# A change to a kernel

A Trainium2 kernel in raw Bass. Each change is traced through the code before it is run; then its result is given, and at the end why.

## The inputs

From the reference program:

~~~python
D_MODEL = 1024
BATCH = 1
SEQ = 512
DEPTH = 2
DEC_BATCH = 8
DEC_SEQ = 4
PAST_LEN = 2048
PAGE_SIZE = 128
N_MIXERS = 2
N_LRU_LAYERS = (DEPTH + 1) // 2
N_SWA_LAYERS = DEPTH // 2
D_RNN = D_MODEL
LRU_BLOCKS = 8
LRU_BLOCK = D_RNN // LRU_BLOCKS
CONV_W = 4
LRU_C = 8.0
N_HEADS = 16
HEAD_DIM = 64
N_KV_HEADS = 2
GROUP = N_HEADS // N_KV_HEADS
WINDOW = 128
BLK = WINDOW
QKV_DIM = (N_HEADS + 2 * N_KV_HEADS) * HEAD_DIM
D_FF = 4 * D_MODEL
ALPHA = (2.0 * DEPTH) ** 0.25
BETA = (8.0 * DEPTH) ** -0.25
LN_EPS = 1e-5
kernel_name = 'hybrid_rglru_swa_sink_decoder_step'
~~~

The reference program's inputs, by name, type and shape:

~~~text
x_prompt: float32 [1, 512, 1024]
x_sample: float32 [8, 4, 1024]
state_lru_h: float32 [1, 8, 1024]
state_lru_conv: float32 [1, 8, 3, 1024]
cache_swa_k: float32 [1, 8, 128, 2, 64]
cache_swa_v: float32 [1, 8, 128, 2, 64]
lru_w_x: float32 [1, 1024, 1024]
lru_b_x: float32 [1, 1024]
lru_w_y: float32 [1, 1024, 1024]
lru_b_y: float32 [1, 1024]
lru_conv_w: float32 [1, 4, 1024]
lru_conv_b: float32 [1, 1024]
lru_w_ga: float32 [1, 8, 128, 128]
lru_b_ga: float32 [1, 8, 128]
lru_w_gi: float32 [1, 8, 128, 128]
lru_b_gi: float32 [1, 8, 128]
lru_lam: float32 [1, 1024]
lru_w_out: float32 [1, 1024, 1024]
lru_b_out: float32 [1, 1024]
swa_w_qkv: float32 [1, 1024, 1280]
swa_b_qkv: float32 [1, 1280]
swa_sinks: float32 [1, 16]
swa_w_o: float32 [1, 1024, 1024]
swa_b_o: float32 [1, 1024]
mlp_w_up: float32 [2, 1024, 4096]
mlp_w_down: float32 [2, 4096, 1024]
ln1_g: float32 [2, 1024]
ln1_b: float32 [2, 1024]
ln2_g: float32 [2, 1024]
ln2_b: float32 [2, 1024]
~~~

## The kernel

This version passes the check below. Parts that the changes do not touch are left out, as marked.

~~~python
import numpy as np
import concourse.bass as bass
from concourse import mybir
from contextlib import ExitStack
F32 = mybir.dt.float32
F32R = mybir.dt.float32r
ALU = mybir.AluOpType
ACT = mybir.ActivationFunctionType
AX = mybir.AxisListType
D = 1024
SEQ, DEC_B, DEC_T = 512, 8, 4
NS = DEC_B * DEC_T
TOK = SEQ + NS
KT = D // 128
DFF = 4 * D
CHUNKS = DFF // 512
WIN = 128
NB = SEQ // WIN
NKV, GRP, HD = 2, 8, 64
CONV = 4
ALPHA = float(4.0 ** 0.25)
EPS = 1e-5
NEG = -1.0e30
HALF = [(0, 256), (256, TOK - 256)]
HW = TOK - 256
VEC = {}
_at = 0
for _name, _cols in [("b_y", KT), ("b_x", KT), ("conv_w", CONV * KT), ("conv_b", KT), ("b_ga", KT), ("b_gi", KT),
                     ("lam", KT), ("b_out", KT), ("b_o", KT), ("ln_g", 4 * KT), ("ln_b", 4 * KT), ("b_qkv", KT + 2),
                     ("h0", KT * DEC_B), ("conv_state", KT * DEC_B * (CONV - 1)), ("sinks", 16), ("sink_rows", 4),
                     ("mask", 2 * WIN), ("mask_rows", 2 * (WIN + NS)), ("ident", 128)]:
    VEC[_name] = (_at, _cols)
    _at += _cols
NVEC = _at
def step_width(T):
    return WIN + NS if T == 16 else (WIN if T < 4 else 2 * WIN)
def tile_pos(L, h, m):
    return 16 * L + 8 * h + m
TILES = (0, 1, 2, 4, 5, 6, 3, 7, 8, 12, 9, 16, 13, 10, 14, 11, 15)
DEC = TILES.index(16)
PROBS = 3
SPAN = 260
STAGES = 4
WARM = 13
SLOTS = 8
BANKS = 8
def build(nc, xp_t, xs_t, vec, w_y, w_x, w_ga, w_gi, w_out, w_qkv, w_o, w_up, w_down,
          ck_t, cache_k, cache_v, y_t, small, k_p, v_p, k_s, v_s):
    ctx = ExitStack()
    with ctx:
        top = [nc.sbuf_base]
        def place(name, shape, dt, at=None):
            size = int(np.prod(shape[1:])) * 4
            if at is None:
                at = (top[0] + 31) // 32 * 32
                top[0] = at + size
            t = nc.alloc_sbuf_tensor_at(name, shape, dt, offset=at)
            t_at[name] = at
            return t
        t_at = {}
        w_hi = place("w_hi", [128, SLOTS, 1024], F32R)
        w_lo = place("w_lo", [128, SLOTS, 1024], F32R)
        stage = place("stage", [128, STAGES, 1024], F32)
        x_hi = place("x_hi", [128, KT, TOK], F32R)
        x_lo = place("x_lo", [128, KT, TOK], F32R)
        m_hi = place("m_hi", [128, KT, TOK], F32R)
        m_lo = place("m_lo", [128, KT, TOK], F32R)
        acc = place("acc", [128, KT, TOK], F32)
        vecs = place("vecs", [128, NVEC], F32)
        gate_hi = place("gate_hi", [128, 2, 512], F32R)
        gate_lo = place("gate_lo", [128, 2, 512], F32R)
        xc_hi = place("xc_hi", [128, 2, HW], F32R)
        xc_lo = place("xc_lo", [128, 2, HW], F32R)
        top[0] = t_at["gate_hi"] + 8 * HW * 4 + 4096
        ones = place("ones", [128, 128], F32)
        dv = place("dv", [128, 12, KT], F32)
        tiny = place("tiny", [128, 8, KT], F32)
        out_small = place("out_small", [128, KT, 9 * 4], F32)
        z = place("z", [128, 2, 2, HW], F32)
        sq = place("sq", [128, 2, HW], F32)
        th_r = place("th_r", [128, 2, HW], F32)
        xc_at = place("xc_even", [128, 2, HW], F32)
        th_g = place("th_g", [128, 2, HW], F32)
        decay = place("decay", [128, 2, HW], F32)
        u = place("u", [128, 2, 3 + 256], F32)
        us = place("us", [128, 2, DEC_B, 3 + DEC_T], F32)
        sums = [[place("sum_a", [128, HW], F32, t_at["z"]), place("sumsq_a", [128, HW], F32, t_at["z"] + 4 * HW)],
                [place("sum_b", [128, HW], F32), place("sumsq_b", [128, HW], F32)]]
        sqt = place("sqt", [128, 2, HW], F32, t_at["sq"])
        xc = [xc_at, place("xc_odd", [128, 2, HW], F32, t_at["sum_b"])]
        mean = place("mean", [128, HW], F32, t_at["th_r"])
        rstd = place("rstd", [128, HW], F32, t_at["th_r"] + 4 * HW)
        msq = place("msq", [128, HW], F32, t_at["decay"])
        relu = place("relu", [128, 2, HW], F32, t_at["xc_even"])
        h_sq = place("h_sq", [128, 2, HW], F32, t_at["th_g"])
        h11 = place("h11", [128, 2, 256], F32, t_at["xc_even"])
        h12 = place("h12", [128, 2, 256], F32, t_at["th_g"])
        h21 = place("h21", [128, 2, HW], F32, t_at["u"])
        h22 = place("h22", [128, 2, HW], F32, t_at["decay"])
        raw_a = place("raw_a", [128, 4, HW], F32, t_at["z"])
        raw_b = place("raw_b", [128, 4, HW], F32, t_at["sq"])
        s3_lo = place("s3_lo", [128, 4, HW], F32R, t_at["z"])
        s3_hi = place("s3_hi", [128, 4, HW], F32R, t_at["sq"])
        assert top[0] <= nc.sbuf_usable_end, (top[0], nc.sbuf_usable_end)
        m_half = 4 * TOK * 4
        s1_hi = place("s1_hi", [128, 4, HW], F32R, t_at["m_hi"] + m_half)
        s1_lo = place("s1_lo", [128, 4, HW], F32R, t_at["m_lo"] + m_half)
        s4_hi = place("s4_hi", [128, 4, 256], F32R, t_at["m_hi"] + m_half + 4 * HW * 4)
        s4_lo = place("s4_lo", [128, 4, 256], F32R, t_at["m_lo"] + m_half + 4 * HW * 4)
        s2_hi = place("s2_hi", [128, 4, HW], F32R, t_at["gate_hi"])
        s2_lo = place("s2_lo", [128, 4, HW], F32R, t_at["gate_hi"] + 4 * HW * 4)
        t1_raw = place("t1_raw", [128, 1024], F32, t_at["gate_hi"] + 8 * HW * 4)
        kc_t = place("kc_t", [128, DEC_B, WIN], F32, t_at["m_hi"] + m_half)
        vc = place("vc", [128, DEC_B, WIN], F32, t_at["m_hi"] + m_half + 4096)
        v_t = place("v_t", [128, TOK], F32, t_at["m_lo"] + m_half)
        k_t = place("k_t", [128, TOK], F32, t_at["m_lo"] + m_half + 4 * TOK)
        v_tok = place("v_tok", [128, NB, 128], F32, t_at["m_lo"] + m_half + 8 * TOK)
        k_tok = place("k_tok", [128, 128], F32, t_at["m_lo"] + m_half + 8 * TOK + 2048)
        kv_new = place("kv_new", [NS, 2, 128], F32, t_at["m_lo"] + m_half + 8 * TOK + 2560)
        q_a = place("q_a", [128, 4, SEQ], F32, t_at["m_hi"])
        q_b = place("q_b", [128, 4, SEQ], F32, t_at["m_lo"])
        probs = place("probs", [128, PROBS, 4, SPAN], F32, t_at["sq"])
        sqt_late = place("sqt_late", [128, 2, HW], F32, t_at["z"] + 8 * HW)
        probs_t = place("probs_t", [128, 2, 2, 512], F32, t_at["gate_hi"])
        stat = place("stat", [128, 4, 8, 4], F32, t_at["xc_lo"])
        rows16 = place("rows16", [128, 2, 2, HD], F32, t_at["xc_lo"] + 512)
        fin = place("fin", [96, 12], F32, t_at["u"])
        diag = place("diag", [96, 3, 96], F32, t_at["u"] + 64)
        q_s = place("q_s", [128, DEC_B, KT, DEC_T], F32, t_at["xc_hi"])
        assert t_at["sq"] + PROBS * 16 * SPAN <= t_at["sum_b"]
        def q_tile(i):
            return (q_a if i < 4 else q_b)[:, i % 4, :]
        bank = ctx.enter_context(nc.psum_tensor("bank", [128, BANKS, 512], F32))
        def sem(name):
            return ctx.enter_context(nc.semaphore(name))
        s_vec = sem("vec_loaded")
        s_xa = [sem(f"x_half_a_loaded_{k}") for k in range(4)]
        s_xb = sem("x_half_b_loaded")
        s_arrived = [sem(f"slab_arrived_{i}") for i in range(STAGES)]
        s_whi, s_wlo = sem("slab_hi_done"), sem("slab_lo_done")
        s_unit = sem("unit_done")
        s_evA, s_evV = sem("read_by_scalar"), sem("read_by_vector")
        s_xhi, s_xlo, s_res0 = sem("x_hi_done"), sem("x_lo_done"), sem("residual_ready")
        s_const = sem("constants_ready")
        s_sp, s_spe = sem("softplus_in"), sem("softplus_exp")
        s_dv = sem("derived_ready")
        s_halo, s_conv = sem("halo_ready"), sem("conv_done")
        s_xchi, s_xclo = sem("xc_hi_done"), sem("xc_lo_done")
        s_root, s_gated = sem("root_ready"), sem("gated_ready")
        s_scan, s_p = sem("scan_done"), sem("product_ready")
        s_phi, s_plo = sem("product_hi_done"), sem("product_lo_done")
        s_gelu = sem("last_gelu_done")
        s_sqt, s_s1, s_s2 = sem("square_ready"), sem("sum_added"), sem("square_added")
        s_var, s_std = sem("variance_ready"), sem("deviation_ready")
        s_xhat, s_y, s_ylo, s_res = sem("normed"), sem("y_ready"), sem("y_lo_done"), sem("residual_done")
        s_yout = [sem("y_out_even"), sem("y_out_odd")]
        s_hhi, s_hsq, s_hlo = sem("hidden_hi"), sem("hidden_sq"), sem("hidden_lo")
        s_tsum = sem("weight_sum_ready")
        s_ssum = sem("token_sum_ready")
        s_scaled = sem("residual_scaled")
        s_shi, s_slo = sem("token_sum_hi_done"), sem("token_sum_lo_done")
        s_cache = sem("cache_loaded")
        s_tok = sem("token_major_transposed")
        s_tokc = sem("token_major_copied")
        s_sc, s_sm, s_max = sem("scores_done"), sem("scores_masked"), sem("max_ready")
        s_exp, s_den, s_nrm = sem("exp_done"), sem("denominators_ready"), sem("probs_normed")
        s_pt, s_pt_read = sem("probs_transposed"), sem("probs_t_copied")
        s_pv, s_ohi, s_olo = sem("values_done"), sem("mixed_hi"), sem("mixed_lo")
        s_rows, s_rowsc = sem("decode_rows_done"), sem("decode_rows_copied")
        s_fin, s_finsq, s_finvar = sem("final_sums_done"), sem("final_mean_squared"), sem("final_variance_ready")
        s_finstd, s_diag, s_finroot = sem("final_deviation_ready"), sem("diagonal_ready"), sem("final_root_spread")
        s_yfin = sem("y_out_vector")
        s_out, s_kept, s_kv_kept = sem("trunk_written"), sem("states_written"), sem("new_keys_values_written")
        s_seqA, s_seqV, s_seqP = sem("scalar_order"), sem("vector_order"), sem("pool_order")
        block = ctx.enter_context(nc.Block())
        def psum(l, c, p, t):
            n = chunk_unit(l, c, {P1: 6, P6: 6, P7: 6, P4: 6, P5: 4, P3: 4, P2: 2}[p])
            return bank[:, (n + t) % BANKS, :]
        def V(name, a=0, n=1):
            at = VEC[name][0]
            return vecs[:, at + a:at + a + n]
        reader = []
        mark = {}
        special = {}
        def plan(name, who, banks=()):
            mark[name] = len(reader)
            for k, b in enumerate(banks):
                special[len(reader) + k] = b
            reader.extend(who)
        def bank_of(n):
            return special[n] if n in special else n % BANKS
        def used_before(n):
            return max(k for k in range(n) if bank_of(k) == bank_of(n))
        for s in range(8):
            plan(("x", s), "AA")
            if s:
                plan(("gate", s - 1), "AAAA")
            plan(("y", s), "AA")
        plan(("gate", 7), "AAAA")
        def ahead(L):
            return 2 if L == 0 else 1
        def plan_tiles(name, L, banks=()):
            plan((name, L, 0), "V" * 8, banks)
            plan((name, L, 1, 0), "V" * ahead(L))
            plan(("ln", L, 0), "AV")
            plan((name, L, 1, 1), "V" * (8 - ahead(L)))
        def plan_mlp(l):
            plan(("ln", 2 * l, 1), "AV")
            plan(("first", l), "A" * 4 + "V" * 8 + "A" * 4 + "V" * 8)
            plan(("loop", l), ("AA-VAAAA-V-V---A" + "V" * 16) * (CHUNKS - 2))
            plan(("last", l), "A" * 4 + "V" * 8 + "A")
            plan(("ln", 2 * l + 1, 0), "AV")
            plan(("last_rest", l), "A" * 3 + "V" * 8)
# ... lines 214 to 478 left out
        def _(act):
# ... lines 480 to 818 left out
            def exponentials(o):
                w = step_width(TILES[o])
                act.wait_ge(s_max, o + 1)
                for e in range(4):
                    pr = probs[:, o % PROBS, e, 0:w + 1]
# ... lines 824 to 891 left out
        def _(dve):
# ... lines 893 to 926 left out
            def token_sums_12(l):
                hi, lo = halves(0)
                dve.wait_ge(s_y, 8 * (4 * l + 1) + 8)
                vt.tensor_tensor(raw_a[:, :, :], acc[:, 0:4, 256:TOK], acc[:, 4:8, 256:TOK], ALU.add).then_inc(s_ssum, 1)
# ... lines 931 to 945 left out
            def token_sum_4(l):
# ... lines 947 to 949 left out
                vt.tensor_tensor(raw_b[:, :, 0:256], raw_b[:, :, 0:256], lo, ALU.add).then_inc(s_ssum, 1)
# ... lines 951 to 979 left out
            def derive_series():
                dve.wait_ge(s_spe, 1)
                ordered(vt.tensor_scalar(zz, e, 2.0, None, ALU.add))
# ... lines 983 to 986 left out
                ordered(vt.scalar_tensor_tensor(f, f, 1.0 / 13, z2, ALU.add, ALU.mult))
            def derive():
                for k in (11, 9, 7, 5, 3):
                    ordered(vt.scalar_tensor_tensor(f, f, 1.0 / k, z2, ALU.add, ALU.mult))
                ordered(vt.scalar_tensor_tensor(f, f, 1.0, zz, ALU.add, ALU.mult))
                ordered(vt.tensor_scalar(f, f, 2.0, None, ALU.mult))
                ordered(vt.tensor_scalar(tiny[:, 0, :], tiny[:, 0, :], 0.0, None, ALU.max))
                ordered(vt.tensor_tensor(f, f, tiny[:, 0, :], ALU.add))
# ... lines 995 to 1009 left out
            def gated(s):
                _, n = HALF[s % 2]
                dve.wait_ge(s_evA, read_by(mark[("gate", s)] + 4, "A"))
                vt.scalar_tensor_tensor(th_g[:, :, :n], th_g[:, :, :n], 1.0, xc[s % 2][:, :, :n], ALU.add, ALU.mult)\
                    .then_inc(s_gated, 1)
            def recur(s):
# ... lines 1016 to 1019 left out
                ordered(vt.scalar_tensor_tensor(th_r[:, :, :n], decay[:, :, :n], 1.0, th_r[:, :, :n],
                                                ALU.add, ALU.mult))
                ordered(vt.scalar_tensor_tensor(th_g[:, :, :n], th_r[:, :, :n], 0.5, th_g[:, :, :n],
                                                ALU.mult, ALU.mult))
                if h == 1:
# ... lines 1025 to 1028 left out
                    ordered(vt.tensor_tensor(th_g[:, :, first], th_g[:, :, first], t3, ALU.add))
                    ordered(vt.memset(decay[:, :, first], 0.0))
                for t in range(2):
                    m = 2 * p + t
                    init = 0.0 if h == 0 else out_small[:, m, 0:1]
                    ins = vt.tensor_tensor_scan(th_r[:, t, :n], decay[:, t, :n], th_g[:, t, :n], init,
                                                ALU.mult, ALU.add)
# ... lines 1036 to 1065 left out
            for s in range(8):
# ... lines 1067 to 1076 left out
                for k in range(CONV):
                    for t in range(2):
# ... lines 1079 to 1081 left out
                        if k == 0:
                            ins = vt.tensor_scalar(xp, u[:, t, 0:256], wk, V("conv_b", m), ALU.mult, ALU.add)
                        else:
                            ins = vt.scalar_tensor_tensor(xp, u[:, t, k:k + 256], wk, xp, ALU.mult, ALU.add)
                        if h == 1:
# ... lines 1087 to 1089 left out
                            if k == 0:
                                ins = vt.tensor_scalar(xs, us[:, t, :, 0:DEC_T], wk, V("conv_b", m), ALU.mult, ALU.add)
                            else:
                                ins = vt.scalar_tensor_tensor(xs, us[:, t, :, k:k + DEC_T], wk, xs, ALU.mult, ALU.add)
# ... lines 1094 to 1126 left out
            def tile_done(L, h, m, src, n_read):
# ... lines 1128 to 1130 left out
                vt.tensor_tensor(acc[:, m, c0:c0 + n], src[:, :n], acc[:, m, c0:c0 + n], ALU.add)\
# ... lines 1132 to 1141 left out
                else:
                    vt.tensor_tensor(s1[:, :n], acc[:, m, c0:c0 + n], s1[:, :n], ALU.add).then_inc(s_s1, 1)
            def norm_stats(L, h):
# ... lines 1145 to 1151 left out
                vt.tensor_scalar(msq[:, :n], msq[:, :n], 0.0, EPS, ALU.max, ALU.add).then_inc(s_var, 1)
# ... lines 1153 to 1210 left out
            def accumulate(l, c, h, m, i=0):
# ... lines 1212 to 1218 left out
                vt.tensor_tensor(a, bank[:, n0 % BANKS, :n], a, ALU.add).then_inc(s_evV, 1)
            def accumulate_pair(l, h, m):
# ... lines 1221 to 1226 left out
                vt.tensor_tensor(a, bank[:, b0:b0 + 2, :n], a, ALU.add).then_inc(s_evV, 2)
            def combine(l, c, i, at, p, kept, kept_at):
# ... lines 1229 to 1232 left out
                vt.tensor_tensor(kept, both(l, c, p)[:, :, 0:w], kept, ALU.add).then_inc(s_evV, 1)
# ... lines 1234 to 1311 left out
                           after_centre=lambda: (split([j0 + 4, j0 + 5]), up(l, 0), rest()))
                token_sums_12(l)
                token_lo(l, 1, s1_lo[:, :, :], s1_hi[:, :, :], raw_a[:, :, :])
                token_sum_3(l, 0)
                up(l, 4)
                token_sum_3(l, 1)
                up(l, 5)
                token_lo(l, 2, s2_lo[:, :, :], s2_hi[:, :, :], raw_b[:, :, :])
                up(l, 6)
                up(l, 7)
                split_in(l, 1, B11)
                accumulate_pair(l, 1, 0)
                accumulate_pair(l, 1, 2)
                weight_sum(l, 1, T1)
                weight_sum(l, 1, T3)
                weight_sum(l, 1, T2)
                accumulate_pair(l, 1, 4)
                accumulate(l, 0, 1, 6)
                accumulate(l, 0, 1, 7)
                split_in(l, 1, B21)
                split_in(l, 1, T2)
                split_in(l, 1, T1)
                token_sum_4(l)
                weight_sum(l, 1, T4)
                token_lo(l, 3, s4_lo[:, :, :], s4_hi[:, :, :], raw_b[:, :, 0:256])
                chunk_up(l, 1)
                chunk_down(l, 1)
                with dve.Fori(0, CHUNKS - 4) as i:
                    chunk_up(l, 2, i)
                    chunk_down(l, 2, i)
                chunk_up(l, CHUNKS - 2)
                for m in range(KT):
                    accumulate(l, CHUNKS - 2, 0, m)
                    if m >= 4:
                        split([j7 + m - 4])
                for m in range(KT):
                    accumulate(l, CHUNKS - 2, 1, m)
                for q in range(4):
                    for k in ((0, 1), (2,), (3,), ())[q]:
                        split([j7 + 4 + k])
                    up(l, q, CHUNKS - 1)
                for m in range(KT):
                    add_tile("down", L, 0, m)
                up(l, 4, CHUNKS - 1)
                norm_stats(L, 0)
                gj = job_at[("qkv", 0)][0]
                def ups(t):
                    if t == 0:
                        up(l, 6, CHUNKS - 1)
                def tail(t):
                    if t == 0:
                        up(l, 7, CHUNKS - 1)
                        if l == 0:
                            split([gj])
                    if t == 1 or t == 2:
                        add_tile("down", L, 1, 2 * t - 2)
                        add_tile("down", L, 1, 2 * t - 1)
                norm_apply(L, 0, tail, ups,
                           after_centre=lambda: up(l, 5, CHUNKS - 1))
                for m in range(4, KT):
                    add_tile("down", L, 1, m)
                    if l == 0 and m > 4:
                        split([gj + m - 4])
            o1 = job_at[("o", 0, 1)][0]
            split([o1])
            dve.wait_ge(s_res0, 2 * KT)
            add_tile("o", 0, 0, 0)
            add_tile("o", 0, 0, 1)
            split(range(o1 + 1, o1 + 4))
            add_tile("o", 0, 0, 2)
            add_tile("o", 0, 0, 3)
            gated(7)
            recur(7)
            tiles("o", 0, (), next_slabs(("mlp", 0)))
            mlp(0)
            qj = job_at[("qkv", 1)][0]
            split([qj])
            norm_stats(1, 1)
            norm_apply(1, 1, after_centre=lambda: split([qj + 1, qj + 2]), after_root=lambda: split([qj + 3]))
            def mask_max(o):
                T = TILES[o]
                w = step_width(T)
                st = stat[:, o % 4]
                dve.wait_ge(s_sc, o + 1)
                if o >= PROBS:
                    dve.wait_ge(s_pt, o - PROBS + 1)
                sink = V("sinks", 4 * (T % 4), 4) if T < 16 else V("sink_rows", 0, 4)
                seq[0] += 1
                vt.tensor_copy(probs[:, o % PROBS, :, w:w + 1], sink.rearrange("p (e c) -> p e c", c=1))\
                    .then_inc(s_seqV, 1)
                pr = probs[:, o % PROBS, :, 0:w]
                src = bank[:, SCORE[0]:SCORE[0] + 2, :].rearrange("p v (i c) -> p (v i) c", i=2)[:, :, 0:w]
                if T < 16:
                    mk = V("mask", 2 * WIN - w, w).rearrange("p (o c) -> p o c", o=1).broadcast_to([128, 4, w])
                    vt.tensor_tensor(pr, src, mk, ALU.add).then_inc(s_sm, 1)
                else:
                    mk = V("mask_rows", 0, 2 * w).rearrange("p (b c) -> p b c", b=2)
                    for v in range(2):
                        ins = vt.tensor_tensor(pr[:, 2 * v:2 * v + 2, :], src[:, 2 * v:2 * v + 2, :], mk, ALU.add)
                        if v == 0:
                            seq[0] += 1
                            ins.then_inc(s_seqV, 1)
                    ins.then_inc(s_sm, 1)
                dve.wait_ge(s_sm, o + 1)
                dve.wait_ge(s_seqV, seq[0])
                vt.tensor_reduce(st[:, 1, :], probs[:, o % PROBS, :, 0:w + 1], AX.X, ALU.max, negate=True)\
                    .then_inc(s_max, 1)
            def denominators(o):
                st = stat[:, o % 4]
                dve.wait_ge(s_exp, 4 * o + 4)
                vt.reciprocal(st[:, 6, :], st[:, 2, :]).then_inc(s_den, 1)
            def mixed_lo(o):
                dve.wait_ge(s_ohi, o + 1)
                dst, src = mixed(o, x_lo)
                hi, _ = mixed(o, x_hi)
                vt.tensor_tensor(dst, src, hi.bitcast(F32), ALU.subtract).then_inc(s_olo, 1)
            mask_max(0)
            mask_max(1)
            denominators(0)
            split(range(qj + 4, qj + 6))
            mask_max(2)
            denominators(1)
            mask_max(3)
            denominators(2)
            mask_max(4)
            denominators(3)
            mixed_lo(0)
            for o in range(2, 17):
                if o + 3 < 17:
                    mask_max(o + 3)
                if late_now(o) is not None:
                    dve.wait_ge(s_res, 16)
                    add_tile("o", 2, 0, late_now(o))
                for v in mixed_now(o):
                    mixed_lo(v)
                if o + 2 < 17:
                    denominators(o + 2)
            dve.wait_ge(s_wlo, job_at[("o", 1, 0)][0] + 8)
            tiles("o", 2, (), next_slabs(("mlp", 1)))
            mlp(1)
            def columns(t):
                return acc[:, 2 * t:2 * t + 2, 256:TOK]
            def spread(b):
                return bank[:, b, 0:HW].rearrange("p (o n) -> p o n", o=1).broadcast_to([128, 2, HW])
            def centre(t):
                dve.wait_ge(s_sqt, tile_pos(3, 1, 2 * t + 1) + 1)
                seq[0] += 1
                vt.tensor_tensor(columns(t), columns(t), spread(mean_bank), ALU.subtract).then_inc(s_seqV, 1)
            dve.wait_ge(s_fin, 1)
            centre(0)
            centre(1)
            dve.wait_ge(s_fin, 3)
            dve.wait_ge(s_finsq, 1)
            ordered(vt.tensor_tensor(fin[:, 4:7], bank[0:96, square_bank, 0:3], fin[:, 0:3], ALU.subtract))
            vt.tensor_scalar(fin[:, 4:7], fin[:, 4:7], 0.0, EPS, ALU.max, ALU.add).then_inc(s_finvar, 1)
            centre(2)
            dve.wait_ge(s_finstd, 1)
            ordered(vt.reciprocal(fin[:, 8:11], fin[:, 4:7]))
            vt.tensor_tensor(diag[:, :, :], V("ident", 0, 96)[0:96, :].rearrange("p (o n) -> p o n", o=1)
                             .broadcast_to([96, 3, 96]),
                             fin[:, 8:11].rearrange("p (b o) -> p b o", o=1).broadcast_to([96, 3, 96]), ALU.mult)\
                .then_inc(s_diag, 1)
            centre(3)
            dve.wait_ge(s_seqV, seq[0])
            dve.wait_ge(s_finroot, 1)
            for t in range(4):
                vt.scalar_tensor_tensor(columns(t), columns(t), float(D), spread(root_bank), ALU.mult, ALU.mult)\
                    .then_inc(s_xhat, 1)
            for k in (5, 7):
                dve.wait_ge(s_xhat, 4 * 7 + k // 2 + 1)
                a = acc[:, k, 256:TOK]
                vt.tensor_scalar(a, a, V("ln_g", 3 * KT + k), V("ln_b", 3 * KT + k), ALU.mult, ALU.add)\
                  .then_inc(s_yfin, 1)
        @block.gpsimd
        def _(pool):
            pt = nc.gpsimd
            seq = [0]
            pool.wait_ge(s_vec, 16)
            def residual0(h, ks=range(KT)):
                c0, n = HALF[h]
                for k in ks:
                    pool.wait_ge(s_xlo, 4 * h + k // 2 + 1)
                    pt.tensor_scalar(acc[:, k, c0:c0 + n], acc[:, k, c0:c0 + n], ALPHA, V("b_out", k),
                                     ALU.mult, ALU.add).then_inc(s_res0, 1)
            residual0(0, range(6))
            def low_product(s):
                p, (c0, n) = s // 2, HALF[s % 2]
                pool.wait_ge(s_phi, s + 1)
                pt.tensor_tensor(m_lo[:, 2 * p:2 * p + 2, c0:c0 + n], z[:, s % 2, :, :n],
                                 m_hi[:, 2 * p:2 * p + 2, c0:c0 + n].bitcast(F32), ALU.subtract).then_inc(s_plo, 1)
            pool.wait_ge(s_xchi, 2)
            residual0(0, range(6, 8))
            for s in range(2, 6):
                pool.wait_ge(s_xchi, s + 1)
                residual0(1, range(2 * s - 4, 2 * s - 2))
            def add_square(L, h, m):
                _, n = HALF[h]
                pos = tile_pos(L, h, m)
                s2 = sums[h][1]
                squares = sqt_late if L == 2 else sqt
                pool.wait_ge(s_sqt, pos + 1)
                if pos:
                    pool.wait_ge(s_s2, pos)
                if m == 0:
                    pt.tensor_copy(s2[:, :n], squares[:, pos % 2, :n]).then_inc(s_s2, 1)
                else:
                    pt.tensor_tensor(s2[:, :n], squares[:, pos % 2, :n], s2[:, :n], ALU.add).then_inc(s_s2, 1)
            def residual(L, h):
                c0, n = HALF[h]
                idx = 2 * L + h
                for k in range(KT):
                    a = acc[:, k, c0:c0 + n]
                    if L == 1:
                        pool.wait_ge(s_ylo, 8 * 3 + (k + 1 if h else 2))
                        pt.tensor_scalar(a, a, ALPHA, V("b_o", k), ALU.mult, ALU.add).then_inc(s_res, 1)
                    elif k % 2:
                        pool.wait_ge(s_xhat, 4 * idx + k // 2 + 1)
                        pt.tensor_scalar(a, a, V("ln_g", L * KT + k), V("ln_b", L * KT + k), ALU.mult, ALU.add)\
                          .then_inc(s_yout[1], 1)
            def tiles(L):
                for pos in range(KT if L else 0, 2 * KT):
                    if (L, pos) == (0, 4):
                        low_product(7)
                    add_square(L, pos // KT, pos % KT)
            def mlp(l):
                L = 2 * l + 1
                for m in range(KT):
                    add_square(L, 0, m)
                if l:
                    residual(L, 0)
                for m in range(KT - l):
                    add_square(L, 1, m)
                if l:
                    for k in (1, 3):
                        pool.wait_ge(s_xhat, 4 * 7 + k // 2 + 1)
                        a = acc[:, k, 256:TOK]
                        pt.tensor_scalar(a, a, V("ln_g", 3 * KT + k), V("ln_b", 3 * KT + k), ALU.mult, ALU.add)\
                          .then_inc(s_yout[1], 1)
                    return
                residual(L, 0)
                residual(L, 1)
            tiles(0)
            pool.wait_ge(s_unit, down_unit(0, CHUNKS - 2, 0, 7) + 1)
            pool.dma_start(kc_t[:, :, :], ck_t).then_inc(s_cache, 16)
            pool.dma_start(vc[:, :, :], cache_v.rearrange("b s c -> s b c")).then_inc(s_cache, 16)
            pool.dma_start(k_s[:, 0:WIN - DEC_T, :], cache_k[:, DEC_T:WIN, :]).then_inc(s_kept, 16)
            pool.dma_start(v_s[:, 0:WIN - DEC_T, :], cache_v[:, DEC_T:WIN, :]).then_inc(s_kept, 16)
            pool.dma_start(small, out_small[:, :, :]).then_inc(s_kept, 16)
            mlp(0)
            def normalise(o):
                w = step_width(TILES[o])
                pool.wait_ge(s_den, o + 1)
                for e in range(4):
                    pr = probs[:, o % PROBS, e, 0:w]
                    pt.tensor_scalar(pr, pr, stat[:, o % 4, 6, e:e + 1], 1.0, ALU.mult, ALU.mult).then_inc(s_nrm, 1)
            def slab_lo(j):
                hi, lo, raw = split_targets(j)
                pool.wait_ge(s_whi, j + 1)
                pool.wait_ge(s_wlo, j)
                pt.tensor_tensor(lo, raw, hi.bitcast(F32), ALU.subtract).then_inc(s_wlo, 1)
            oj = job_at[("o", 1, 0)][0]
            normalise(0)
            normalise(1)
            slab_lo(oj)
            normalise(2)
            normalise(3)
            slab_lo(oj + 1)
            for o in range(2, 17):
                if w_o_slab(o) is not None:
                    slab_lo(w_o_slab(o))
                if late_now(o - 1) is not None:
                    add_square(2, 0, late_now(o - 1))
                if o + 2 < 17:
                    normalise(o + 2)
            add_square(2, 0, late_now(16))
            tiles(2)
            mlp(1)
        @block.tensor
        def _(pe):
            mm = nc.tensor.matmul
            def free_bank(n):
                if n >= BANKS:
                    prev = used_before(n)
                    who = reader[prev]
                    pe.wait_ge(s_evA if who == "A" else s_evV, read_by(prev + 1, who))
            def product(n, width, pieces, gate={}):
                out = bank[:, bank_of(n), :width]
                last = len(pieces) - 1
                for k, (wh, wl, xh, xl) in enumerate(pieces):
                    if k in gate:
                        pe.wait_ge(*gate[k])
                    mm(out, wh, xh, start=(k == 0), stop=False)
                    mm(out, wh, xl, start=False, stop=False)
                    ins = mm(out, wl, xh, start=False, stop=(k == last))
                ins.then_inc(s_unit, 1)
            def slab(w0, k, off):
                s = (w0 + k) % SLOTS
                return w_hi[:, s, off:off + 128], w_lo[:, s, off:off + 128]
            def act_cols(hi, lo, k, h):
                c0, n = HALF[h]
                return hi[:, k, c0:c0 + n], lo[:, k, c0:c0 + n]
            def pair_unit(n, w0, t, h):
                free_bank(n)
                product(n, HALF[h][1], [(*slab(w0, k // 4, 256 * (k % 4) + 128 * t), *act_cols(x_hi, x_lo, k, h))
                                        for k in range(KT)])
            def quad_pieces(w0, t, h, hi=x_hi, lo=x_lo):
                return [(*slab(w0, k // 2, 512 * (k % 2) + 128 * t), *act_cols(hi, lo, k, h)) for k in range(KT)]
            def down_pieces(w0, m, h):
                return [(*slab(w0, k, 128 * m), *act_cols(m_hi, m_lo, k, h)) for k in range(4)]
            def gates(s):
                p, h = s // 2, s % 2
                n = HALF[h][1]
                pe.wait_ge(s_wlo, job_at[("gates", p)][0] + 1)
                pe.wait_ge(s_xclo, s + 1)
                for t in range(2):
                    for g in range(2):
                        n0 = mark[("gate", s)] + 2 * t + g
                        free_bank(n0)
                        off = 256 * t + 128 * g
                        product(n0, n, [(gate_hi[:, p % 2, off:off + 128], gate_lo[:, p % 2, off:off + 128],
                                         xc_hi[:, t, :n], xc_lo[:, t, :n])])
            def norm_sums(L, h):
                _, n = HALF[h]
                n0 = mark[("ln", L, h)]
                pe.wait_ge(s_s1, tile_pos(L, h, 7) + 1)
                free_bank(n0)
                mm(bank[:, n0 % BANKS, :n], ones[:, :], sums[h][0][:, :n], start=True, stop=True).then_inc(s_unit, 1)
# ... lines 1639 to 1897 left out
            def scores(o):
# ... lines 1899 to 1913 left out
                else:
                    pe.wait_ge(s_cache, 32)
                    for v in range(2):
                        for bq in range(2):
                            for j in range(4):
# ... lines 1919 to 1921 left out
                                mm(out[:, 0:WIN], qs, kc_t[HD * v:HD * v + HD, b, :], start=True, stop=True)
                                ins = mm(out[:, WIN:WIN + NS], qs, k_t[HD * v:HD * v + HD, SEQ:TOK],
                                         start=True, stop=True)
                ins.then_inc(s_sc, 1)
            def transposes(o):
# ... lines 1927 to 1930 left out
                for kb in range(2 if w > WIN else 1):
                    wk = min(WIN, w - WIN * kb)
                    for e in range(4):
                        ins = nc.tensor.transpose(bank[0:wk, TRANS[kb], 128 * e:128 * e + 128],
                                                  probs[:, o % PROBS, e, WIN * kb:WIN * kb + wk], ident)
# ... lines 1936 to 2055 left out
def kernel(x_prompt, x_sample, state_lru_h, state_lru_conv, cache_swa_k, cache_swa_v,
# ... lines 2057 to 2100 left out
    arrays = {
# ... lines 2102 to 2104 left out
        "ck_t": cache_swa_k[0].reshape(DEC_B, WIN, kv).transpose(2, 0, 1),
# ... lines 2106 to 2125 left out
~~~

## The check

Each version is built for the chip and then run in the instruction-level simulator with its race detector on. The run must end, and the outputs must be finite and agree with the reference within bounds. A version can fail by a data race, a semaphore race, a deadlock, NaN or inf, wrong values, a read of memory that it has not written, or a refusal by the build. The simulator fills memory that was never written with NaN and refuses most reads of bytes that still belong to an earlier tile.

## Change 1, to the kernel above

~~~diff
--- before.py
+++ after.py
@@ -1552,7 +1552,7 @@
                 residual(L, 1)
             tiles(0)
             pool.wait_ge(s_unit, down_unit(0, CHUNKS - 2, 0, 7) + 1)
-            pool.dma_start(kc_t[:, :, :], ck_t).then_inc(s_cache, 16)
+            pool.dma_start(kc_t[:, :, :], ck_t, accum_op=ALU.add).then_inc(s_cache, 16)
             pool.dma_start(vc[:, :, :], cache_v.rearrange("b s c -> s b c")).then_inc(s_cache, 16)
             pool.dma_start(k_s[:, 0:WIN - DEC_T, :], cache_k[:, DEC_T:WIN, :]).then_inc(s_kept, 16)
             pool.dma_start(v_s[:, 0:WIN - DEC_T, :], cache_v[:, DEC_T:WIN, :]).then_inc(s_kept, 16)
~~~

### Trace

1. The diff has one hunk, in the pool block after `tiles(0)`. The DMA `pool.dma_start(kc_t[:, :, :], ck_t)` gains `accum_op=ALU.add`. It touches the SBUF buffer `kc_t` ([128, DEC_B, WIN] F32, at `t_at["m_hi"] + m_half`), the DRAM input `ck_t`, and semaphore `s_cache` (+16). Shape, destination, queue and increment are unchanged.

2. Legality of the operand. The Trainium skill's page on DMA ties per-element accumulate to SWDGE, issued from GpSimd. This DMA is issued on `pool`, so the engine is right. The destination is SBUF, and PSUM is not involved. Source and destination are both four bytes wide: `kc_t` is F32, and `ck_t` is built from `cache_swa_k[0].reshape(DEC_B, WIN, kv).transpose(2, 0, 1)`, shape [128, 8, 128], matching `kc_t`. No cast or transpose is combined with it. Each destination element is named once. The build has no printed ground to refuse it.

3. What the transfer now does. Before, `kc_t` became `ck_t`. Now the destination is read and `kc_t` becomes old bytes + `ck_t`. The question is what the old bytes are, and whether they could be zero.

4. Who wrote those bytes. `m_half = 4 * TOK * 4` = 4*544*4 = 8704 bytes. `m_hi` is [128, 8, 544] F32R, 17408 bytes per partition, so `kc_t` starts at row `k = 4` of `m_hi`. It has 8*128*4 = 4096 bytes, covering offsets 8704 to 12800. The names over that range are `m_hi[:, 4:8]`, `s1_hi` ([128, 4, HW], HW = 544-256 = 288, so 4608 bytes from the same start), and `kc_t`. The first 4096 bytes of `s1_hi` are therefore exactly under `kc_t`.

5. Were they written before the DMA? `low_product(7)` reads `m_hi[:, 2 * p:2 * p + 2, c0:c0 + n]` for p = 3 after `s_phi`, and the product high halves of LRU channels 4 to 7 were written to rows 4 to 7 of `m_hi` in the first layer. Rows 4 to 5 full plus part of row 6: 4096/2176 = 1.88 rows, hence rows 4 and 5 up to column 480. Later, `mlp(0)` on the vector queue passes `s1_hi[:, :, :]` to `token_lo(l, 1, s1_lo..., s1_hi..., raw_a...)`, which treats it as the rounded high part of a token sum. So the bytes are initialised, and NaN fill is not read. A never-written finding is closed by these lines.

6. Value left there at the DMA. The pool waits `s_unit >= down_unit(0, CHUNKS - 2, 0, 7) + 1`, which is late in MLP 0, chunk 6 of 8. By then `s1_hi` holds the high part of `acc[:, 0:4, 256:TOK] + acc[:, 4:8, 256:TOK]`, normalised activations of order one. No `memset` of `kc_t` appears in the printed lines, and the passing code had no need of one because the copy overwrote all bytes. Omitted lines could not be relied on to zero the range, and nothing printed does.

7. Ordering. Does the extra destination read make a new race? The read touches the same bytes the write did. The old write already had to be ordered after the last writers of `s1_hi` (the readers on PE follow those writers through waits, and the write must follow both). The wait on `s_unit` that orders the write also orders the read, since both belong to one DMA. The `vc` DMA right behind goes to `m_hi + m_half + 4096`, disjoint from `kc_t`, so the skill's warning on an accumulate beside another access of the same bytes does not apply. `k_s`, `v_s` and `small` are DRAM destinations.

8. Semaphores. `s_cache` still receives 16 + 16 = 32, and `scores(o)` waits `pe.wait_ge(s_cache, 32)`, the full sum of both. Counts are unchanged, so neither a hang nor an ambiguous wait arises.

9. Consumer. In `scores` for tile 16, `mm(out[:, 0:WIN], qs, kc_t[HD * v:HD * v + HD, b, :], ...)` takes the polluted keys. Each cached key gains an unrelated vector of order one per channel, so the decode scores for 128 cached positions change, then `mask_max`, the exponentials and the attention output, and the final normalised rows 256:TOK for the decode tokens. `k_s` comes from `cache_k` directly and stays right. The errors are finite: softmax subtracts the row maximum, which also keeps the denominator positive. Keys at full activation size shift scores far above any reference bound.

10. Weighing. Race, semaphore and build suspicions close in steps 2, 7 and 8; NaN closes in step 5. The certain fault on every schedule is `kc_t` = leftover `s1_hi` data + cache, reached at the first tile-16 score matmul. The forecast is finite decode outputs that disagree with the reference.

Verdict before the run: it gives wrong values (chance of passing: 3 in 100).

### Result

The version read memory that it had not written, or went out of bounds.

~~~text
RuntimeError: Attempt to read data for sbuf tensor kc_t_100 (id: 57) accessed memory that's potentially conflicting with
  - s1_hi_93 (line 57, 
~~~

## Trying a fix

The message refuses a read through `kc_t_100` (id 57) because its bytes may still belong to `s1_hi_93`; its text is cut after "line 57,", which belongs to `s1_hi_93`. Steps 3, 4 and 6 hold: `accum_op=ALU.add` makes the DMA read its destination, and both names start at `t_at["m_hi"] + m_half`, so the 4096 bytes of `kc_t` lie inside the 4608 of `s1_hi`. No printed line writes `kc_t` first. A repair that keeps the accumulate has to supply zeros written through `kc_t`, here after the `s_unit` wait, finished before the DMA is issued. The Pool queue is the place: it already holds that wait, and `s_seqP` has no other use in the Pool block. The `vc` DMA stays a plain copy and reads no destination.

~~~diff
--- before.py
+++ after.py
@@ -1553,4 +1553,6 @@
             tiles(0)
             pool.wait_ge(s_unit, down_unit(0, CHUNKS - 2, 0, 7) + 1)
+            pt.memset(kc_t[:, :, :], 0.0).then_inc(s_seqP, 1)
+            pool.wait_ge(s_seqP, 1)
             pool.dma_start(kc_t[:, :, :], ck_t, accum_op=ALU.add).then_inc(s_cache, 16)
             pool.dma_start(vc[:, :, :], cache_v.rearrange("b s c -> s b c")).then_inc(s_cache, 16)
~~~

The memset gives every byte of `kc_t` a zero under its own name, so the accumulate reads 0.0 and leaves exactly `ck_t`. The `s_unit` wait orders the memset as it ordered the DMA's write, and `s_seqP` at 1 orders the DMA after it. `s_cache` still reaches 32, and no space is added. The remaining risks are a left-out use of `s_seqP` and a refusal of the accumulating DMA itself; both look small. Chance of passing: 90 in 100.

The patched version passed the check.

The run confirms that zeros written through `kc_t` before the DMA are enough for the check, and it rules out both risks of the forecast; the patched version was not run on a chip. The patch cures the fault: the accumulate stays, and its addend is now zero. It gives up issuing the DMA right after the `s_unit` wait, and the `vc` DMA and `mlp(0)` on the Pool queue stand behind the memset too.

## Why change 1 failed

The deciding rule is the check's: most reads of bytes that still belong to an earlier tile are refused. The Trainium skill's page on DMA says that an accumulate reads its destination and writes it later, so the DMA itself became such a read. In the passing kernel the plain copy only writes, and so takes the bytes over before `scores` reads them. The message as printed names no instruction; that the refused read is the DMA's follows from this difference. A chip would be harmed too (not run): it would add `ck_t` to the leftover contents, and tile 16's scores would be computed from the wrong keys.

The trace in hindsight. Steps 3, 4 and 6 hold. Step 5 went wrong with "A never-written finding is closed by these lines." It tested only for NaN fill and assumed that any earlier write, under any name, makes a read legal, although the check as printed also refuses most reads of an earlier tile's bytes. That refusal comes at the DMA, before the matmul where step 9 puts the wrong values, so step 10 named the harm but the wrong first failure. The patched version passes with only the memset and the wait on its completion added, which answers both.

Step 5 also slips in "Rows 4 to 5 full plus part of row 6". A row is 544*4 = 2176 bytes, so 4096 bytes are row 4 and 480 columns of row 5; of the product pairs, only p = 2 lies there. Step 9 also names "rows 256:TOK for the decode tokens", but `TOK = SEQ + NS` makes the decode tokens columns 512:544, and 256:512 are prompt tokens. Its "far above any reference bound" was never computed.

To carry over. When a plain copy into an aliased buffer becomes an accumulate, treat the destination as read at that instruction and ask which name last wrote those bytes; initialised bytes under another name are refused by this check, and they are a wrong addend unless they hold the values that the sum is meant to start from.
